# A change to a kernel

A Trainium2 kernel in raw Bass. Each change is traced through the code before it is run; then its result is given, and at the end why.

## The inputs

From the reference program:

~~~python
D_MODEL = 1024
BATCH = 1
SEQ = 1024
DEPTH = 1
DEC_BATCH = 8
DEC_SEQ = 1
PAST_LEN = 8192
PAGE_SIZE = 128
MIX_WIDTH = D_MODEL
HEAD_DIM = 64
RWKV_WIDTH = MIX_WIDTH // 2
RWKV_HEADS = RWKV_WIDTH // HEAD_DIM
RWKV_DECAY_LORA = 64
RWKV_A_LORA = 64
RWKV_GATE_LORA = 128
RWKV_GN_EPS = 64e-5
SWA_WIDTH = MIX_WIDTH - RWKV_WIDTH
SWA_HEADS = SWA_WIDTH // HEAD_DIM
SWA_KV_HEADS = 2
SWA_GROUP = SWA_HEADS // SWA_KV_HEADS
WINDOW = 128
ROPE_THETA = 10000.0
ATTN_SCALE = HEAD_DIM ** -0.5
D_FF = 2816
CONV_WIDTH = 3
NORM_EPS = 1e-6
MASK_VALUE = -1e30
RWKV_SIZES = (RWKV_WIDTH, RWKV_WIDTH, RWKV_WIDTH, RWKV_DECAY_LORA, RWKV_A_LORA, RWKV_GATE_LORA)
RWKV_COLS = sum(RWKV_SIZES)
SWA_SIZES = (SWA_WIDTH, SWA_KV_HEADS * HEAD_DIM, SWA_KV_HEADS * HEAD_DIM)
PROJ_COLS = RWKV_COLS + sum(SWA_SIZES)
kernel_name = 'hymba_rwkv7_swa_sink_convffn_step'
~~~

The reference program's inputs, by name, type and shape:

~~~text
x_prompt: float32 [1, 1024, 1024]
x_sample: float32 [8, 1, 1024]
state_rwkv_wkv: float32 [1, 8, 8, 64, 64]
state_rwkv_shift: float32 [1, 8, 1792]
cache_swa_k: float32 [1, 8, 128, 2, 64]
cache_swa_v: float32 [1, 8, 128, 2, 64]
state_ffn_conv: float32 [1, 8, 2, 5632]
c_prompt: float32 [1, 1024]
c_sample: float32 [8, 1024]
w_ada: float32 [1, 1024, 6144]
b_ada: float32 [1, 6144]
norm_pre_mix: float32 [1, 1024]
norm_post_mix: float32 [1, 1024]
norm_pre_ffn: float32 [1, 1024]
norm_post_ffn: float32 [1, 1024]
w_in: float32 [1, 1024, 2560]
rwkv_mu: float32 [1, 1792]
rwkv_w0: float32 [1, 512]
rwkv_w_up: float32 [1, 64, 512]
rwkv_a0: float32 [1, 512]
rwkv_a_up: float32 [1, 64, 512]
rwkv_g_up: float32 [1, 128, 512]
rwkv_k_k: float32 [1, 512]
rwkv_k_a: float32 [1, 512]
rwkv_r_k: float32 [1, 8, 64]
rwkv_ln_w: float32 [1, 512]
rwkv_ln_b: float32 [1, 512]
swa_sinks: float32 [1, 8]
w_out: float32 [1, 1024, 1024]
ffn_w_up: float32 [1, 1024, 5632]
ffn_conv_w: float32 [1, 3, 5632]
ffn_conv_b: float32 [1, 5632]
ffn_w_down: float32 [1, 2816, 1024]
~~~

## The kernel

This version passes the check below. Parts that the changes do not touch are left out, as marked.

~~~python
from contextlib import ExitStack
import numpy as np
import concourse.bass as bass
from concourse import mybir
F32 = mybir.dt.float32
F32R = mybir.dt.float32r
U32 = mybir.dt.uint32
BF16 = mybir.dt.bfloat16
ALU = mybir.AluOpType
ACT = mybir.ActivationFunctionType
AX = mybir.AxisListType
P = 128
D = 1024
KD = D // P
T = 1024
NS = 8
N = T + NS
SL = N // 3
HD = 64
RW = 512
NJ = RW // P
RC = 14
PC = 20
FF = 2816
FC = FF // P
CW = 3
C = 64
NCH = T // C
NT = T // P
PW = N + 2
PO = 2
# ... lines 32 to 36 left out
SCALE = HD ** -0.5
BLK = 16
# ... lines 39 to 43 left out
PARAMS = [("b_ada", 48), ("norm_pre_mix", 8), ("norm_post_mix", 8), ("norm_pre_ffn", 8),
# ... lines 45 to 48 left out
    at, n = {}, 0
    for name, width in table:
        at[name] = (n, n + width)
# ... lines 52 to 54 left out
PARAM_AT, PARAM_N = columns(PARAMS)
def build_program(nc, io):
    ctx = ExitStack()
    with ctx:
# ... lines 59 to 64 left out
        def place(names, at):
            out = []
            for name, shape, dt in names:
                out.append(sb(name, shape, dt, at))
                at += (int(np.prod(shape[1:])) * 4 + 31) // 32 * 32
            return out, at
# ... lines 71 to 82 left out
        (PT,), REM = place([("PT", [P, PC, PW], F32)], PT0)
        (xT,), _ = place([("xT", [P, KD, N], F32)], PT0 + 12 * PW * 4)
        (XS,), RING = place([("XS", [P, KD, 2, N], F32R)], REM)
# ... lines 86 to 102 stand in the diff
        (UNI, KB, Dm, DT, MP), at = place([
            ("UNI", [P, 7, NCH, C], F32), ("KB", [P, NCH, C], F32), ("Dm", [P, NCH, C], F32), ("DT", [P, NCH, C], F32),
# ... lines 105 to 108 left out
        VJ, VI, BN, KN, vTm, LT, MkT, KB, Dm, DT, MP = (x[:] for x in (VJ, VI, BN, KN, vTm, LT, MkT, KB, Dm, DT, MP))
        bT, NbT = (BN[:, 0], BN[:, 1]), (BN[:, 1], BN[:, 0])
        kTm, NkT = (KN[:, 0], KN[:, 1]), (KN[:, 1], KN[:, 0])
        Bx, Beta = EB[:, 0:N], EB[:, 0:T].rearrange("p (u c) -> p u c", c=C)
        diagonals = VJ.rearrange("p n (z u) c -> p (n z) (u c)", z=2)
        MdA, MdB = (diagonals[:, x].rearrange("p (c y) -> p c y", y=32) for x in (0, 1))
        (F0, F1), FB = place([("F0", [P, N], F32), ("F1", [P, N], F32)], at)
        (TE, DW, SMP), at = place([("TE", [P, BLK, 32], F32), ("DW", [P, BLK, BLK], F32),
            ("SMP", [P, NJ, 6, NS], F32)], FB)
        keep = nc.alloc_sbuf_tensor_at("keep", [P, T], BF16, offset=base + at)
        (V6, V32, Osm, sa), at = place([
            ("V6", [P, 6, HD], F32), ("V32", [P, 32], F32), ("Osm", [P, 32], F32), ("sa", [P, 32], F32)], at)
        assert at <= end - base
# ... lines 122 to 128 stand in the diff
            ("MO", [P, KD, N], F32), ("X2", [P, KD, N], F32), ("sqs", [P, N], F32), ("sq2", [P, 2, N], F32),
            ("rsC", [P, N], F32)], PT0)
# ... lines 131 to 139 left out
        (X1,), _ = place([("X1", [P, KD, N], F32)], REM)
# ... lines 141 to 147 left out
        def unit(f):
            return f[:, 0:T].rearrange("p (u c) -> p u c", c=C)
        ps = ctx.enter_context(nc.psum_tensor("ps", [P, 8, 512], F32))
# ... lines 151 to 153 left out
        def param(name, n):
            return par[:, PARAM_AT[name][0] + n:PARAM_AT[name][0] + n + 1]
        def params(name):
            return par[:, PARAM_AT[name][0]:PARAM_AT[name][1]]
        def slices(ap):
            return ap.rearrange("p (s t) -> p s t", s=3)
# ... lines 160 to 169 left out
        ones, ident, bones = const("ones"), const("ident"), const("headsum")
        (XG3,), _ = place([("XG3", [P, 3, N], F32)], REM + 5 * N * 4)
        XG = [XG3[:, 1], XG3[:, 2], XG3[:, 0], PT[:, 0, PO:PW]]
        (out_raw,), _ = place([("out_raw", [P, 2, D], F32)], RING + 6 * D * 4)
# ... lines 174 to 178 left out
        zeros_set, silu_c, ada_used, mod_ready = sem("zeros_set"), sem("silu_c"), sem("ada_used"), sem("mod_ready")
# ... lines 180 to 184 left out
        S = {}
# ... lines 186 to 197 left out
        ATT_AT = {step: n + 1 for n, step in enumerate(("keys_turned", "keys_out", "scored", "scores_out", "scores_turned", "probs", "probs_turned", "probs_out", "valued", "mixed"))}
# ... lines 199 to 202 left out
        QUARTERS = ("p1a", "p2a", "Q", "EO", "AR")
# ... lines 204 to 206 left out
        LAST = [(a.rstrip("0123456789"), int(a[len(a.rstrip("0123456789")):])) for a in (
# ... lines 208 to 211 left out
            "chain14 scale1 gate6 gate7 centre_samples0 square_samples0 shift1 chain15 gate8 var_samples0 gated1 rhi1 log_samples0 "
            "std_samples0 outer0 rlo0 scale2 outer1 shift2 gated2 rhi2 rlo1 scale_samples0 hi_samples0 rlo2 lo_samples0"
# ... lines 214 to 222 stand in the diff
                      ("p0", 1), ("chain", 6), ("p2a", 0), ("p2a", 1), ("chain", 7), ("mnk", 0), ("p2a", 2), ("p2a", 3),
                      ("chain", 8), ("mnk", 1), ("p2b", 0), ("chain", 9), ("p2b", 1), ("rate", 0), ("chain", 10), ("W1", 0),
# ... lines 225 to 230 left out
            of_chain = ("chain", "outer")
# ... lines 232 to 238 stand in the diff
                    if x == ("chain", 7):
# ... lines 240 to 247 left out
                pieces = out
# ... lines 249 to 275 left out
        def signal(name):
            return s(HOME[name])
        def nth(name, count):
            return s(HOME[name]), COUNTS[name][count - 1]
        def s(name):
            if name not in S:
                S[name] = sem(name)
            return S[name]
# ... lines 284 to 305 left out
        ADA_A, ADA_B = 16, 32
# ... lines 307 to 434 left out
        def _(pe):
            def ada_tile(n, bank, loads):
                pe.wait_ge(raw_in[n % 4], loads * 16)
                for x in range(2):
                    k = n % 4 * 2 + x
                    strip = slice(32 * (k % 4), 32 * (k % 4) + 32)
                    mm = nc.tensor.matmul(ps[strip, bank, :], cTs[:, k, :], raw[:, n % 4, x * 512:(x + 1) * 512],
                                          start=(k < 4), stop=(k >= 4))
                mm.then_inc(ada_used, 1)
            def ada_turn(g, bank, at):
                pe.wait_ge(s("ada_row"), g + 1)
                for i in range(4):
                    mm = nc.tensor.matmul(ps[:, bank, at + i * 9:at + i * 9 + 9], ada_row[:, i * P:(i + 1) * P],
                                          const("pick9"), start=True, stop=True)
                mm.then_inc(s("ada_turned"), 1)
# ... lines 450 to 489 left out
            def scores(i):
                lo = P if i == 0 else 0
                if i >= 1:
                    pe.wait_ge(s("masked"), 2 * i)
                for j in range(4):
                    for kv in range(2):
                        h = slice(HD * kv, HD * kv + HD)
                        mm = nc.tensor.matmul(ps[:, 2 * kv + j // 2, (j % 2) * 2 * P + lo:(j % 2 + 1) * 2 * P],
                                              PT[h, 14 + j, PO + i * P:PO + (i + 1) * P],
                                              PT[h, 18, PO + (i - 1) * P + lo:PO + (i + 1) * P], start=True, stop=True)
                        if j == 3:
                            mm.then_inc(s("scored"), 1)
            def turn_probs(u):
                i = u // 2
                pe.wait_ge(s("probs"), u + 1)
                if u >= 1:
                    pe.wait_ge(s("probs_turned"), u)
                for j in range(4):
                    for kt in range(2):
                        if i == 0 and kt == 0:
                            continue
                        mm = nc.tensor.transpose(ps[:, 4 + j // 2, ((j % 2) * 2 + kt) * P:((j % 2) * 2 + kt + 1) * P],
                                                 S4[:, u % 4, j, kt * P:(kt + 1) * P], ident)
                mm.then_inc(s("probs_turns"), 1)
            def values(i):
                pe.wait_ge(s("probs_turned"), 2 * i + 2)
                if i >= 1:
                    pe.wait_ge(s("mixed"), i)
                else:
                    pe.wait_ge(s("kvrow_ready"), 1)
                kts = (1,) if i == 0 else (0, 1)
                for j in range(4):
                    for kt in kts:
                        for kv in range(2):
                            mm = nc.tensor.matmul(ps[HD * kv:HD * kv + HD, 6, j * P:(j + 1) * P],
# ... lines 525 to 576 stand in the diff
                                          start=True, stop=True)
# ... lines 578 to 580 left out
            def piece_of(piece, j, x):
                half = x // 2 if piece in QUARTERS else x
                first = x % 2 == 0 or piece not in QUARTERS
                par, n = j % 2, half_count(j, half)
                chunks = range(4 * x, 4 * x + 4) if piece in QUARTERS else range(8 * x, 8 * x + 8)
                def unit_product(side, stationary, moving, crossed):
                    for c in chunks:
                        for g in range(2):
                            m = moving(HEADS[g], c)
                            w = m.shape[1] * (m.shape[2] if len(m.shape) == 3 else 1)
                            at = 256 * side + c % 8 // 2 * w
# ... lines 592 to 594 left out
                        mm.then_inc(signal(piece + "_mm"), 1)
# ... lines 596 to 604 stand in the diff
                    mm.then_inc(signal("p_decay"), 1)
                elif piece == "rate":
                    pe.wait_ge(*nth("sig_decay", j + 1))
# ... lines 608 to 610 left out
                    mm.then_inc(signal("p_rate"), 1)
                elif piece == "norm":
                    pe.wait_ge(*nth("sig_rate", j + 1))
                    pe.wait_ge(*nth("k_square", j + 1))
                    by_head_sum(4, F3).then_inc(signal("p_norm"), 1)
                elif piece == "bonus":
                    pe.wait_ge(*nth("k_floor", j + 1))
                    pe.wait_ge(*nth("rkk", j + 1))
# ... lines 619 to 624 stand in the diff
                                                  PT[HEADS[g], 8 + j, PO + c * C:PO + (c + 1) * C], ident[HEADS[g], HEADS[g]],
# ... lines 626 to 636 left out
                elif piece == "p1a":
                    if first:
                        pe.wait_ge(*nth("alpha", j + 1))
                        pe.wait_ge(*nth("beta", j + 1))
                        pe.wait_ge(*nth("ends_ready", j + 1))
# ... lines 642 to 648 stand in the diff
                    pe.wait_ge(*nth("low_out", n))
# ... lines 650 to 696 left out
                elif piece == "AR":
# ... lines 698 to 708 stand in the diff
                for h in HEADS:
                    mm = nc.tensor.matmul(ps[h, 7, 0:C], ET[h, place_of(c)], ident[h, h], start=True, stop=(c == 0))
# ... lines 711 to 777 left out
                nc.tensor.matmul(ps[:, 6, 0:NJ * NS], bones, SOUT, start=True, stop=True).then_inc(s("sample_norm"), 1)
# ... lines 779 to 785 stand in the diff
                    elif piece == "chain":
# ... lines 787 to 803 left out
            def mixed(k):
# ... lines 805 to 962 left out
        def _(act):
            mark = [0]
            def link(ins):
                mark[0] += 1
                ins.then_inc(act_step, 1)
                act.wait_ge(act_step, mark[0])
# ... lines 969 to 974 left out
            def ada_out(g, bank):
                act.wait_ge(ada_used, 4 * (g + 1))
                if g >= 1:
                    act.wait_ge(s("ada_turned"), g)
                nc.scalar.activation(ada_row[:], ps[:, bank, :], ACT.Copy).then_inc(s("ada_row"), 1)
# ... lines 980 to 1021 left out
            def exps(u):
                i = u // 2
                lo = P if i == 0 else 0
                act.wait_ge(s("maxed"), u + 1)
                for j in range(4):
                    nc.scalar.activation(S4[:, u % 4, j, lo:], S4[:, u % 4, j, lo:], ACT.Exp, bias=nm[:, u % 4, j:j + 1],
                                         accum_out=den[:, u % 4, j:j + 1])
                nc.scalar.activation(sk[:, u % 4, :], sk[:, u % 4, :], ACT.Exp).then_inc(s("exped"), 1)
            def move(u):
                i = u // 2
                act.wait_ge(s("probs_turns"), u + 1)
                if u >= 2:
                    act.wait_ge(s("valued"), i)
                kt = slice(1, 2) if i == 0 else slice(0, 2)
                nc.scalar.activation(PR[:, u % 2, :, kt, :],
                                     ps[:, 4:6, :].rearrange("p b (j k c) -> p (b j) k c", k=2, c=P)[:, :, kt, :],
                                     ACT.Copy).then_inc(s("probs_turned"), 1)
            def mixed_out(i):
                act.wait_ge(s("valued"), i + 1)
# ... lines 1041 to 1077 stand in the diff
                u = slice(8 * half, 8 * half + 8)
                side = const("side")
                if piece == "decay":
                    act.wait_ge(*nth("p_decay", j + 1))
                    if j >= 1:
# ... lines 1083 to 1107 stand in the diff
                    act.wait_ge(*nth("k_log", j + 1))
                    nc.scalar.activation(F3, F3, ACT.Exp, scale=-0.5).then_inc(signal("k_norm"), 1)
                elif piece == "expr":
                    act.wait_ge(*nth("scan", j + 1))
# ... lines 1112 to 1160 left out
                elif piece == "EO":
                    act.wait_ge(*nth("EO_mm", n))
                    if j >= 1:
                        act.wait_ge(s("state_mm"), NCH * j)
                    out = two_wide(half)
# ... lines 1166 to 1171 stand in the diff
                if j == NJ - 1:
                    act.wait_ge(s("mix_lo_r"), 1)
                nc.scalar.activation(XG[j], PT[:, j, PO:PW], ACT.Square).then_inc(s("gn_square"), 1)
# ... lines 1175 to 1197 left out
            def log_samples():
                act.wait_ge(s("sample_norm"), SAMPLE_AT["var"])
                nc.scalar.activation(SSTD, ps[:, 6, 0:NJ * NS].rearrange("p (j b) -> p j b", b=NS), ACT.Ln, bias=eps[:, 1:2],
                                     scale=1.0 / HD).then_inc(s("sample_norm"), 1)
# ... lines 1202 to 1208 left out
            def whi_out(n):
                if n < 2:
                    act.wait_ge(s("first_out"), 32)
                    if n == 1:
                        act.wait_ge(w_lo, PC + 1)
                    nc.scalar.activation(spl[:, n, 0], out_raw[:, n], ACT.Copy).then_inc(w_hi, 1)
                else:
# ... lines 1216 to 1222 stand in the diff
                    elif j == NJ:
                        if piece == "square":
# ... lines 1225 to 1379 left out
            for t in range(3):
# ... lines 1381 to 1385 left out
                nc.scalar.activation(Z[:, 1, THIRDS[t]], ps[:, 3 + t, 0:SL], ACT.Identity,
                                     bias=col(PARAM_AT["ffn_conv_b"][0], 2 * FC - 1),
                                     scale=col(PARAM_AT["ffn_conv_w"][0] + 2 * 2 * FC, 2 * FC - 1)).then_inc(s("third_out"), 1)
# ... lines 1389 to 1410 left out
        def _(pool):
            pool.wait_ge(proj_ready, PC)
            nc.gpsimd.memset(DW[:], 0.0).then_inc(s("d_zero"), 1)
            pool.wait_ge(s("d_zero"), 1)
            nc.gpsimd.memset(DW[:].rearrange("p r x -> p (r x)")[:, 0:BLK * BLK:BLK + 1], 1.0).then_inc(s("sets"), 1)
            nc.gpsimd.memset(keep[:], 1.0).then_inc(s("d_zero"), 1)
            pool.wait_ge(s("d_zero"), 2)
            nc.gpsimd.memset(keep[:, 0:T:C], 0.0).then_inc(s("sets"), 1)
# ... lines 1419 to 1425 stand in the diff
                pool.wait_ge(*nth("exp_r", j + 1))
                if j >= 2:
                    pool.wait_ge(s("state_ready"), NCH * (j - 1))
                nc.gpsimd.tensor_tensor(Aff[j % 2], const("eye").unsqueeze(1).broadcast_to([P, NCH, C]),
                                        R[j % 2][:, :, C - 1:C].broadcast_to([P, NCH, C]), ALU.mult).then_inc(s("aff"), 1)
# ... lines 1431 to 1449 left out
            for n in POOL_STEPS:
                if n == POOL_STEPS[0]:
                    pool.wait_ge(s("sample_step"), 1)
                    step = nc.gpsimd.tensor_tensor(sTmp, over_k(V32), over_v(2), ALU.mult)
                elif n == POOL_STEPS[1]:
                    pool.wait_ge(s("sample_step"), 2)
                    step = nc.gpsimd.tensor_tensor(sWKV, sWKV, sTmp, ALU.add)
                else:
                    pool.wait_ge(s("sample_step"), 3)
                    step = nc.gpsimd.tensor_tensor(sTmp, sWKV, over_v(4), ALU.mult)
# ... lines 1460 to 1507 left out
        def _(dve):
            mark, past = [0], [0]
            def link(ins):
                mark[0] += 1
                ins.then_inc(dve_step, 1)
                dve.wait_ge(dve_step, mark[0] + past[0])
# ... lines 1514 to 1527 left out
            def modulation(first, count, bank):
                dve.wait_ge(s("ada_turned"), (first + count) // 4)
                a = PARAM_AT["b_ada"][0] + first
                return nc.vector.tensor_tensor(mod[:, first:first + count, :],
                                               ps[:, bank, 0:count * 9].rearrange("p (n c) -> p n c", c=9),
                                               par[:, a:a + count].unsqueeze(2).broadcast_to([P, count, 9]), ALU.add)
# ... lines 1534 to 1597 left out
            def mask_max(u):
                i, kv, v, b = u // 2, u % 2, u % 4, u % 2
# ... lines 1600 to 1605 left out
                nc.vector.scalar_tensor_tensor(S4[:, v, :, lo:], sc, SCALE, win, ALU.mult, ALU.add).then_inc(s("masked"), 1)
# ... lines 1607 to 1611 left out
                nc.vector.tensor_scalar(nm[:, v], mx[:, v], -1.0, None, ALU.mult).then_inc(s("maxed"), 1)
            def normalise(u):
                i, v = u // 2, u % 4
                lo = P if i == 0 else 0
                dve.wait_ge(s("exped"), u + 1)
                link(nc.vector.tensor_tensor(den[:, v], den[:, v], sk[:, v], ALU.add))
                link(nc.vector.reciprocal(rd[:, v], den[:, v]))
# ... lines 1619 to 1653 stand in the diff
                return m[rows].unsqueeze(1).broadcast_to([rows.stop - rows.start, 8, C])
            def d_wait(j, k):
                dve.wait_ge(s("d_step"), j * D_STEPS + k)
            def piece_of(piece, j, x):
                half = x // 2 if piece in QUARTERS else x
                par, n = j % 2, half_count(j, half)
# ... lines 1660 to 1662 left out
                if piece == "scan":
                    dve.wait_ge(*nth("sig_decay", j + 1))
                    if j == 0:
                        dve.wait_ge(s("sets"), 2)
                    nc.vector.tensor_tensor_scan(F0[:, 0:T], keep[:], F0[:, 0:T], 0.0, ALU.mult, ALU.add
# ... lines 1668 to 1681 stand in the diff
                    dve.wait_ge(*nth("k_rate", j + 1))
                    link(nc.vector.scalar_tensor_tensor(F3, k, param("rwkv_k_k", j), F3, ALU.mult, ALU.mult))
                    nc.vector.tensor_tensor(F1[:], F1[:], F3, ALU.mult).then_inc(signal("kk"), 1)
                elif piece == "bonus":
                    dve.wait_ge(*nth("p_bonus", j + 1))
                    nc.vector.tensor_tensor(slices(k), ps[:, 4:7, 0:SL], slices(v), ALU.mult).then_inc(signal("bonus"), 1)
                elif piece == "alpha":
# ... lines 1689 to 1693 left out
                    nc.vector.tensor_scalar(Alpha[:, :, 0:1], unit(F3)[:, :, 0:1], -1.0, None, ALU.mult
                                            ).then_inc(signal("alpha"), 1)
                elif piece == "kappa":
# ... lines 1697 to 1703 stand in the diff
                elif piece == "ends":
                    dve.wait_ge(*nth("alpha", j + 1))
                    dve.wait_ge(s("aff"), j + 1)
                    nc.vector.tensor_tensor(R[par], unit(r), R[par], ALU.mult).then_inc(signal("ends_ready"), 1)
# ... lines 1708 to 1720 left out
                    nc.vector.tensor_tensor(MkT[:, u], two_wide(half)[:, :, 1 - par], all8(const("after")), ALU.mult
                                            ).then_inc(signal("mkt_out"), 1)
# ... lines 1723 to 1755 left out
                elif piece == "AR":
                    dve.wait_ge(*nth("AR_mm", n))
                    for z in range(2):
                        dst = AFF_R[par][:, :, 8 * half + z:8 * half + 8:2].rearrange("p x u c -> p u x c")
# ... lines 1760 to 1765 stand in the diff
                    dve.wait_ge(s("states_out"), 16 * j)
                nc.vector.tensor_copy(ST[:, c], ps[:, 7, 0:C]).then_inc(s("state_ready"), 1)
            def outer(j, half):
                first = C if half == 0 else 0
# ... lines 1770 to 1773 left out
            def sample(n):
# ... lines 1775 to 1792 left out
            def scale(j):
# ... lines 1794 to 1831 left out
            def low_out(n):
                dve.wait_ge(w_hi, PC + n + 1)
                if n < 2:
# ... lines 1835 to 1841 stand in the diff
                    elif piece == "update":
                        sample(x)
# ... lines 1844 to 2191 left out
~~~

## The check

Each version is built for the chip and then run in the instruction-level simulator with its race detector on. The run must end, and the outputs must be finite and agree with the reference within bounds. A version can fail by a data race, a semaphore race, a deadlock, NaN or inf, wrong values, a read of memory that it has not written, or a refusal by the build. The simulator fills memory that was never written with NaN and refuses most reads of bytes that still belong to an earlier tile.

## Change 1, to the kernel above

~~~diff
--- before.py
+++ after.py
@@ -86,17 +86,20 @@
         (raw, spl), TMP = place([("raw", [P, 4, D], F32), ("spl", [P, 2, 2, D], F32R)], RING)
         (rs,), _ = place([("rs", [P, N], F32)], TMP)
         (ada_row,), _ = place([("ada_row", [P, 512], F32)], TMP + 8 * N)
-        (S4, PR, VA, Kf, Vf, KTs, kvrow, sS, sP, sPT, mx, nm, sk, den, rd), at = place([
-            ("S4", [P, 4, 4, 2 * P], F32), ("PR", [P, 2, 4, 2, P], F32),
-            ("VA", [P, NT, P], F32), ("Kf", [P, NS, P], F32), ("Vf", [P, NS, P], F32), ("KTs", [P, NS, P], F32),
+        LOOP = REM + 4 * (N + 64)
+        (S4, PR, Kf, Vf, VA), at = place([
+            ("S4", [P, 4, 4, 2 * P], F32), ("PR", [P, 2, 4, 2, P], F32), ("Kf", [P, NS, P], F32), ("Vf", [P, NS, P], F32),
+            ("VA", [P, NT, P], F32)], LOOP)
+        (KTs,), at = place([("KTs", [P, NS, P], F32)], at + 4 * T)
+        (kvrow, sS, sP, sPT, mx, nm, sk, den, rd), at = place([
             ("kvrow", [NS, 2, P], F32), ("sS", [P, 64], F32), ("sP", [64, P], F32), ("sPT", [P, 64], F32),
             ("mx", [P, 4, 4], F32), ("nm", [P, 4, 4], F32), ("sk", [P, 4, 4], F32), ("den", [P, 4, 4], F32),
-            ("rd", [P, 4, 4], F32)], REM)
-        assert at <= RING, (at, RING)
+            ("rd", [P, 4, 4], F32)], at + 4 * (BLK * BLK + 64))
+        assert at <= RING - 3 * 4 * T, (at, RING)
         (dif,), _ = place([("dif", [P, 2, N], F32)], TMP)
         rope = PT[:, 10:12, PO:PW]
-        (VJ, EB, VI, BN, KN, vTm, LT, MkT, DA, dtmp), at = place([
-            ("VJ", [P, 2, NCH, C], F32), ("EB", [P, N + 64], F32), ("VI", [P, 2, NCH, C], F32), ("BN", [P, 2, NCH, C], F32),
+        (EB, VJ, VI, BN, KN, vTm, LT, MkT, DA, dtmp), at = place([
+            ("EB", [P, N + 64], F32), ("VJ", [P, 2, NCH, C], F32), ("VI", [P, 2, NCH, C], F32), ("BN", [P, 2, NCH, C], F32),
             ("KN", [P, 2, NCH, C], F32), ("vTm", [P, NCH, C], F32), ("LT", [P, NCH, C], F32), ("MkT", [P, NCH, C], F32),
             ("DA", [P, BLK, BLK], F32), ("dtmp", [P, 64], F32)], REM)
         assert at <= RING - 3 * 4 * T
@@ -122,7 +125,10 @@
         (sTmp,), at2 = place([("sTmp", [P, 32, HD], F32)], FB - 2 * 4 * N)
         assert at2 <= FB
         sTmp = sTmp[:]
-        F4, F3 = PT[:, 18, PO:PW], PT[:, 19, PO:PW]
+        F3 = PT[:, 19, PO:PW]
+        (F4_first,), _ = place([("F4_first", [P, N], F32)], RING + 5 * 4 * T)
+        def F4(j):
+            return F4_first[:] if j == 0 else PT[:, 18, PO:PW]
         SM48, OR = PT[0:48, 12, 0:RW], PT[0:NS, 12, RW:2 * RW]
         sWKV = PT[:, 18:20].rearrange("p c w -> p (c w)")[:, 0:32 * HD].rearrange("p (v k) -> p v k", k=HD)
         (MO, X2, sqs, sq2, rsC), at2 = place([
@@ -214,9 +220,8 @@
             ).split()]
         def order(j):
             if j < 0:
-                return [("decay", 0), ("sample", 0), ("rate", 0), ("sample", 1), ("norm", 0), ("floor", 0), ("root", 0), ("sample", 2), ("kf", 0),
-                        ("rkk", 0), ("sample", 3), ("kk", 0), ("bonus", 0), ("sample", 4), ("scan", 0), ("expr", 0), ("exps", 0),
-                        ("alpha", 0), ("kappa", 0), ("beta", 0), ("ends", 0)]
+                return [(x, 0) for x in ("decay", "scan", "rate", "kf", "norm", "floor", "rkk", "root", "kk", "bonus", "expr", "exps",
+                                         "alpha", "kappa", "beta", "ends")]
             pieces = [("p1a", 0), ("p1a", 1), ("chain", 0), ("p1a", 2), ("low", 0), ("chain", 1), ("p1a", 3), ("chain", 2),
                       ("nbt", 0), ("values", 0), ("chain", 3), ("low", 1), ("values", 1), ("turn", 0), ("turn", 1),
                       ("solve", 0), ("chain", 4), ("p1b", 0), ("p0", 0), ("nbt", 1), ("decay", 0), ("chain", 5), ("p1b", 1),
@@ -232,7 +237,9 @@
             if j == NJ:
                 return LAST
             if j == 0:
-                pieces = [x for x in pieces if x[0] not in of_chain]
+                pieces = [("sample", 0)] + [x for x in pieces if x[0] not in of_chain]
+                for n, behind in ((1, ("p1a", 1)), (2, ("p1a", 3)), (3, ("p0", 0)), (4, ("p0", 1))):
+                    pieces.insert(pieces.index(behind) + 1, ("sample", n))
             if j == NJ - 1:
                 out, n = [], 0
                 for x in pieces:
@@ -525,52 +532,6 @@
                                                   VA[:, i - 1 + kt, HD * kv:HD * kv + HD], PR[:, kv, j, kt, :],
                                                   start=(kt == kts[0]), stop=(kt == 1))
                 mm.then_inc(s("valued"), 1)
-            pe.wait_ge(mod_ready, 1)
-            scores(0)
-            for i in range(NT):
-                if i + 1 < NT:
-                    scores(i + 1)
-                g = ADA_A // 4 + i
-                if i >= 1:
-                    ada_turn(g - 1, 7, 0)
-                turn_probs(2 * i)
-                if i >= 1:
-                    pe.wait_ge(s("mod_added"), i)
-                for n in range(4 * i, 4 * i + 4):
-                    ada_tile(n, 7, (ADA_A + PC) // 4 + i + 1)
-                turn_probs(2 * i + 1)
-                values(i)
-            ada_turn((ADA_A + ADA_B) // 4 - 1, 7, 0)
-            def sample_attention(n):
-                if n == 0:
-                    pe.wait_ge(s("cache_in"), 32)
-                    pe.wait_ge(s("masked"), 2 * NT)
-                    for b in range(NS):
-                        mm = nc.tensor.transpose(ps[:, b // 4, (b % 4) * P:(b % 4 + 1) * P], Kf[:, b, :], ident)
-                    mm.then_inc(s("sample_att"), 1)
-                elif n == 1:
-                    pe.wait_ge(s("sample_att"), ATT_AT["keys_out"])
-                    for b in range(NS):
-                        for kv in range(2):
-                            h = slice(HD * kv, HD * kv + HD)
-                            mm = nc.tensor.matmul(ps[:, 2 + kv, b * 4:b * 4 + 4], KTs[h, b, :],
-                                                  PT[h, 14:18, PO + T + b], start=True, stop=True)
-                    mm.then_inc(s("sample_att"), 1)
-                elif n == 2:
-                    pe.wait_ge(s("sample_att"), ATT_AT["scores_out"])
-                    nc.tensor.transpose(ps[0:64, 0, 0:P], sS[:], ident).then_inc(s("sample_att"), 1)
-                elif n == 3:
-                    pe.wait_ge(s("sample_att"), ATT_AT["probs"])
-                    nc.tensor.transpose(ps[:, 2, 0:64], sP[:], ident[0:64, 0:64]).then_inc(s("sample_att"), 1)
-                elif n == 4:
-                    pe.wait_ge(s("sample_att"), ATT_AT["probs_out"])
-                    for b in range(NS):
-                        for kv in range(2):
-                            mm = nc.tensor.matmul(ps[HD * kv:HD * kv + HD, 1, b * 4:b * 4 + 4],
-                                                  Vf[:, b, HD * kv:HD * kv + HD], sPT[:, b * 8 + kv * 4:b * 8 + kv * 4 + 4],
-                                                  start=True, stop=True)
-                    mm.then_inc(s("sample_att"), 1)
-                    pe.wait_ge(s("sample_att"), ATT_AT["mixed"])
             def by_head_sum(bank, src):
                 for t in range(3):
                     mm = nc.tensor.matmul(ps[:, bank + t, 0:SL], bones, src[:, t * SL:(t + 1) * SL],
@@ -596,9 +557,10 @@
                 if piece == "decay":
                     if j == 0:
                         pe.wait_ge(s("tanh_w"), 1)
-                        pe.wait_ge(s("mixed"), NT)
                     else:
                         pe.wait_ge(*nth("v_tokens", j))
+                        if j == 1:
+                            pe.wait_ge(s("sample_att"), ATT_AT["probs"])
                     for t in range(3):
                         mm = nc.tensor.matmul(ps[:, 4 + t, 0:SL], lora[0:64, j * P:(j + 1) * P],
                                               PT[0:64, 12, PO + t * SL:PO + (t + 1) * SL], start=True, stop=True)
@@ -619,6 +581,8 @@
                     by_head_sum(4, Bx).then_inc(signal("p_bonus"), 1)
                 elif piece == "values":
                     pe.wait_ge(*nth("bonus", j + 1))
+                    if j == 0:
+                        pe.wait_ge(s("sample_att"), ATT_AT["keys_out"])
                     for c in chunks:
                         for g in range(2):
                             mm = nc.tensor.matmul(ps[HEADS[g ^ c % 2], 4 + c % 2, c // 2 * C:c // 2 * C + C],
@@ -642,7 +606,7 @@
                         if j >= 1:
                             pe.wait_ge(*nth("ar_out", n - 2))
                         else:
-                            pe.wait_ge(s("sample_att"), ATT_AT["mixed"])
+                            pe.wait_ge(s("masked"), 2 * NT)
                     unit_product(0, lambda h, c: Beta[h, c], lambda h, c: READS[par][h, :, c], 1)
                 elif piece == "p1b":
                     pe.wait_ge(s("aff"), j + 1)
@@ -698,11 +662,71 @@
                     if first:
                         pe.wait_ge(*nth("o_part", n))
                     unit_product(0, at_place(VJ[:, 0]), lambda h, c: BN[h, :, place_of(c)], 1)
+            FIRST = {1: ("decay", "sig_decay"), 2: ("rate", "sig_rate"), 3: ("norm", "k_floor"), 5: ("bonus", "bonus")}
+            def ada_tiles(i):
+                if i >= 1:
+                    pe.wait_ge(s("mod_added"), i)
+                for n in range(4 * i, 4 * i + 4):
+                    ada_tile(n, 7, (ADA_A + PC) // 4 + i + 1)
+            pe.wait_ge(mod_ready, 1)
+            scores(0)
+            for i in range(NT):
+                if i + 1 < NT:
+                    scores(i + 1)
+                g = ADA_A // 4 + i
+                if i >= 1:
+                    ada_turn(g - 1, 7, 0)
+                if i in FIRST:
+                    piece, taken = FIRST[i]
+                    pe.wait_ge(s("probs_turned"), 2 * i)
+                    pe.wait_ge(s("mixed"), i)
+                    piece_of(piece, 0, 0)
+                    ada_tiles(i)
+                    pe.wait_ge(*nth(taken, 1))
+                    turn_probs(2 * i)
+                else:
+                    turn_probs(2 * i)
+                    ada_tiles(i)
+                turn_probs(2 * i + 1)
+                values(i)
+            ada_turn((ADA_A + ADA_B) // 4 - 1, 7, 0)
+            def sample_attention(n):
+                if n == 0:
+                    pe.wait_ge(s("cache_in"), 32)
+                    for b in range(NS):
+                        mm = nc.tensor.transpose(ps[:, 4 + b // 4, (b % 4) * P:(b % 4 + 1) * P], Kf[:, b, :], ident)
+                    mm.then_inc(s("sample_att"), 1)
+                elif n == 1:
+                    pe.wait_ge(s("sample_att"), ATT_AT["keys_out"])
+                    pe.wait_ge(s("mixed"), NT)
+                    for b in range(NS):
+                        for kv in range(2):
+                            h = slice(HD * kv, HD * kv + HD)
+                            mm = nc.tensor.matmul(ps[:, 6, kv * 32 + b * 4:kv * 32 + b * 4 + 4], KTs[h, b, :],
+                                                  PT[h, 14:18, PO + T + b], start=True, stop=True)
+                    mm.then_inc(s("sample_att"), 1)
+                elif n == 2:
+                    pe.wait_ge(s("sample_att"), ATT_AT["scores_out"])
+                    nc.tensor.transpose(ps[0:64, 6, 0:P], sS[:], ident).then_inc(s("sample_att"), 1)
+                elif n == 3:
+                    pe.wait_ge(s("sample_att"), ATT_AT["probs"])
+                    pe.wait_ge(s("mod_added"), ADA_B // 4)
+                    nc.tensor.transpose(ps[:, 7, 0:64], sP[:], ident[0:64, 0:64]).then_inc(s("sample_att"), 1)
+                elif n == 4:
+                    pe.wait_ge(s("sample_att"), ATT_AT["probs_out"])
+                    for b in range(NS):
+                        for kv in range(2):
+                            mm = nc.tensor.matmul(ps[HD * kv:HD * kv + HD, 7, b * 4:b * 4 + 4],
+                                                  Vf[:, b, HD * kv:HD * kv + HD], sPT[:, b * 8 + kv * 4:b * 8 + kv * 4 + 4],
+                                                  start=True, stop=True)
+                    mm.then_inc(s("sample_att"), 1)
             def chain(j, c):
                 if c == 0:
                     pe.wait_ge(*nth("e_out", 2 * j + 2))
                     if j >= 1:
                         pe.wait_ge(s("o_done"), 2 * j)
+                    else:
+                        pe.wait_ge(s("sample_att"), ATT_AT["mixed"])
                 elif c == 1:
                     pe.wait_ge(*nth("ar_out", 2 * j + 2))
                 pe.wait_ge(s("state_ready"), NCH * j + c)
@@ -779,7 +803,7 @@
             def var_samples():
                 pe.wait_ge(s("sample_norm"), SAMPLE_AT["square"])
                 nc.tensor.matmul(ps[:, 6, 0:NJ * NS], bones, SSTD, start=True, stop=True).then_inc(s("sample_norm"), 1)
-            for j in range(-1, NJ + 1):
+            for j in range(NJ + 1):
                 for piece, x in order(j):
                     if piece == "sample":
                         sample_attention(x)
@@ -1041,37 +1065,6 @@
                 nc.scalar.activation(PT[:, 14:18, PO + i * P:PO + (i + 1) * P],
                                      ps[:, 6, :].rearrange("p (j c) -> p j c", c=P),
                                      ACT.Copy).then_inc(s("mixed"), 1)
-            exps(0)
-            exps(1)
-            for i in range(NT):
-                move(2 * i)
-                if i + 1 < NT:
-                    exps(2 * i + 2)
-                move(2 * i + 1)
-                if i + 1 < NT:
-                    exps(2 * i + 3)
-                ada_out(ADA_A // 4 + i, 7)
-                mixed_out(i)
-            def sample_attention(n):
-                if n == 0:
-                    act.wait_ge(s("sample_att"), ATT_AT["keys_turned"])
-                    nc.scalar.activation(KTs[:], ps[:, 0:2, :].rearrange("p b (i c) -> p (b i) c", c=P),
-                                         ACT.Copy).then_inc(s("sample_att"), 1)
-                elif n == 1:
-                    act.wait_ge(s("sample_att"), ATT_AT["scored"])
-                    nc.scalar.activation(sS[:].rearrange("p (b v g) -> p v b g", v=2, g=4),
-                                         ps[:, 2:4, 0:32].rearrange("p v (b g) -> p v b g", g=4), ACT.Copy).then_inc(s("sample_att"), 1)
-                elif n == 2:
-                    act.wait_ge(s("s_maxed"), 1)
-                    nc.scalar.activation(sP[:], sP[:], ACT.Exp, bias=nm[0:64, 0, 0:1], accum_out=den[0:64, 0, 0:1])
-                    nc.scalar.activation(sk[0:64, 0, 0:1], sk[0:64, 0, 0:1], ACT.Exp).then_inc(s("s_exped"), 1)
-                elif n == 3:
-                    act.wait_ge(s("sample_att"), ATT_AT["probs_turned"])
-                    nc.scalar.activation(sPT[:], ps[:, 2, 0:64], ACT.Copy).then_inc(s("sample_att"), 1)
-                elif n == 4:
-                    act.wait_ge(s("sample_att"), ATT_AT["valued"])
-                    nc.scalar.activation(PT[:, 14:18, PO + T:PW], ps[:, 1, 0:32].rearrange("p (b j) -> p j b", j=4),
-                                         ACT.Copy).then_inc(s("sample_att"), 1)
             def piece_of(piece, j, x):
                 half = x // 2 if piece in QUARTERS else x
                 par, n = j % 2, half_count(j, half)
@@ -1083,25 +1076,32 @@
                         act.wait_ge(*nth("exps", j))
                     nc.scalar.activation(slices(F0[:]), ps[:, 4:7, 0:SL], ACT.Sigmoid, bias=param("rwkv_w0", j)
                                          ).then_inc(signal("sig_decay"), 1)
+                elif piece == "rate" and x == 1:
+                    act.wait_ge(*nth("p_rate", j + 1))
+                    nc.scalar.activation(slices(F1[:]), ps[:, 4:7, 0:SL], ACT.Sigmoid, bias=param("rwkv_a0", j)
+                                         ).then_inc(signal("sig_rate"), 1)
                 elif piece == "rate":
-                    act.wait_ge(*nth("p_rate", j + 1))
                     if j >= 1:
+                        act.wait_ge(*nth("p_rate", j + 1))
                         act.wait_ge(*nth("beta", j))
                         act.wait_ge(*nth("alpha", j))
                         act.wait_ge(s("smp_ready"), j)
+                        nc.scalar.activation(slices(F1[:]), ps[:, 4:7, 0:SL], ACT.Sigmoid, bias=param("rwkv_a0", j)
+                                             ).then_inc(signal("sig_rate"), 1)
                     else:
                         act.wait_ge(s("kvp_out"), 16)
                         act.wait_ge(s("sc_ready"), 1)
-                    nc.scalar.activation(slices(F1[:]), ps[:, 4:7, 0:SL], ACT.Sigmoid, bias=param("rwkv_a0", j)
-                                         ).then_inc(signal("sig_rate"), 1)
                     nc.scalar.activation(F3, PT[:, 4 + j, PO:PW], ACT.Square, scale=param("rwkv_k_k", j)
                                          ).then_inc(signal("k_square"), 1)
                     act.wait_ge(*nth("sig_rate", j + 1))
-                    nc.scalar.activation(F4, F1[:], ACT.Identity, bias=sc_mod[:, j:j + 1], scale=param("rwkv_k_a", j)
+                    nc.scalar.activation(F4(j), F1[:], ACT.Identity, bias=sc_mod[:, j:j + 1], scale=param("rwkv_k_a", j)
                                          ).then_inc(signal("k_rate"), 1)
                 elif piece == "floor":
-                    act.wait_ge(*nth("p_norm", j + 1))
-                    nc.scalar.activation(slices(F3), ps[:, 4:7, 0:SL], ACT.Relu, bias=eps[:, 3:4]).then_inc(signal("k_floor"), 1)
+                    if x != 2:
+                        act.wait_ge(*nth("p_norm", j + 1))
+                        nc.scalar.activation(slices(F3), ps[:, 4:7, 0:SL], ACT.Relu, bias=eps[:, 3:4]).then_inc(signal("k_floor"), 1)
+                    if x == 1:
+                        return
                     act.wait_ge(*nth("k_floor", j + 1))
                     nc.scalar.activation(F3, F3, ACT.Ln, bias=eps[:, 2:3], scale=1.0).then_inc(signal("k_log"), 1)
                 elif piece == "root":
@@ -1166,6 +1166,45 @@
                     nc.scalar.activation(ET[:, u], out[:, :, par], ACT.Copy).then_inc(signal("e_out"), 1)
                     o = PT[:, 8 + j, PO + half * 512:PO + half * 512 + 512].rearrange("p (u z c) -> p z u c", z=2, c=C)
                     nc.scalar.activation(o, by_parity(out[:, :, 1 - par]), ACT.Copy).then_inc(signal("o_part"), 1)
+            FIRST = {1: [("decay", 1)], 2: [("rate", 1), ("rate", 2)], 3: [("floor", 1), ("floor", 2)],
+                     4: [("root", 2), ("expr", 2)], 5: [("exps", 2)]}
+            def first(i, part):
+                for piece, x in FIRST.get(i, []):
+                    if x == part:
+                        piece_of(piece, 0, x)
+            exps(0)
+            exps(1)
+            for i in range(NT):
+                first(i, 1)
+                move(2 * i)
+                if i + 1 < NT:
+                    exps(2 * i + 2)
+                first(i, 2)
+                move(2 * i + 1)
+                if i + 1 < NT:
+                    exps(2 * i + 3)
+                ada_out(ADA_A // 4 + i, 7)
+                mixed_out(i)
+            def sample_attention(n):
+                if n == 0:
+                    act.wait_ge(s("sample_att"), ATT_AT["keys_turned"])
+                    nc.scalar.activation(KTs[:], ps[:, 4:6, :].rearrange("p b (i c) -> p (b i) c", c=P),
+                                         ACT.Copy).then_inc(s("sample_att"), 1)
+                elif n == 1:
+                    act.wait_ge(s("sample_att"), ATT_AT["scored"])
+                    nc.scalar.activation(sS[:].rearrange("p (b v g) -> p v b g", v=2, g=4),
+                                         ps[:, 6, 0:64].rearrange("p (v b g) -> p v b g", v=2, g=4), ACT.Copy).then_inc(s("sample_att"), 1)
+                elif n == 2:
+                    act.wait_ge(s("s_maxed"), 1)
+                    nc.scalar.activation(sP[:], sP[:], ACT.Exp, bias=nm[0:64, 0, 0:1], accum_out=den[0:64, 0, 0:1])
+                    nc.scalar.activation(sk[0:64, 0, 0:1], sk[0:64, 0, 0:1], ACT.Exp).then_inc(s("s_exped"), 1)
+                elif n == 3:
+                    act.wait_ge(s("sample_att"), ATT_AT["probs_turned"])
+                    nc.scalar.activation(sPT[:], ps[:, 7, 0:64], ACT.Copy).then_inc(s("sample_att"), 1)
+                elif n == 4:
+                    act.wait_ge(s("sample_att"), ATT_AT["valued"])
+                    nc.scalar.activation(PT[:, 14:18, PO + T:PW], ps[:, 7, 0:32].rearrange("p (b j) -> p j b", j=4),
+                                         ACT.Copy).then_inc(s("sample_att"), 1)
             VAR_SET = (1, 0, 1, 1)
             def gn_square(j):
                 act.wait_ge(s("centred"), j + 1)
@@ -1216,7 +1255,7 @@
                     early = 1 if n % 4 < 2 else 0
                     act.wait_ge(raw_in[n % 4], ((ADA_A + ADA_B + PC + n) // 4 + 1 - early) * 16)
                     whi(n % 2, n % 4)
-            for j in range(-1, NJ + 1):
+            for j in range(NJ + 1):
                 for piece, x in order(j):
                     if piece == "sample":
                         sample_attention(x)
@@ -1419,7 +1458,7 @@
             def small_copies(j):
                 pool.wait_ge(*nth("kf", j + 1))
                 pool.wait_ge(*nth("kk", j + 1))
-                for n, src in ((0, F3), (2, F4), (3, F1), (4, PT[:, j, PO:PW]), (5, PT[:, 8 + j, PO:PW])):
+                for n, src in ((0, F3), (2, F4(j)), (3, F1), (4, PT[:, j, PO:PW]), (5, PT[:, 8 + j, PO:PW])):
                     ins = nc.gpsimd.tensor_copy(SMP[:, j, n, :], src[:, T:N])
                 ins.then_inc(s("smp_ready"), 1)
             def whole_decay(j):
@@ -1619,35 +1658,6 @@
                 nc.vector.tensor_tensor(S4[:, v, :, lo:], S4[:, v, :, lo:],
                                         rd[:, v].unsqueeze(2).broadcast_to([P, 4, 2 * P - lo]),
                                         ALU.mult).then_inc(s("probs"), 1)
-            mask_max(0)
-            mask_max(1)
-            for i in range(NT):
-                if i >= 1:
-                    modulation(ADA_A + 4 * i - 4, 4, 7).then_inc(s("mod_added"), 1)
-                normalise(2 * i)
-                if i + 1 < NT:
-                    mask_max(2 * i + 2)
-                normalise(2 * i + 1)
-                if i + 1 < NT:
-                    mask_max(2 * i + 3)
-            modulation(ADA_A + ADA_B - 4, 4, 7).then_inc(s("mod_added"), 1)
-            dve.wait_ge(s("mod_added"), ADA_B // 4)
-            nc.vector.tensor_scalar(sc_mod[:], params("rwkv_k_a"), -1.0, 1.0, ALU.mult, ALU.add).then_inc(s("sc_ready"), 1)
-            def sample_attention(n):
-                if n == 2:
-                    dve.wait_ge(s("sample_att"), ATT_AT["scores_turned"])
-                    link(nc.vector.tensor_scalar(sP[:], ps[0:64, 0, 0:P], SCALE, None, ALU.mult))
-                    link(nc.vector.tensor_reduce(mx[0:64, 0, 0:1], sP[:], AX.X, ALU.max))
-                    srow = par[0:64, PARAM_AT["sink_rows"][0]:PARAM_AT["sink_rows"][1]]
-                    link(nc.vector.tensor_tensor(mx[0:64, 0, 0:1], mx[0:64, 0, 0:1], srow, ALU.max))
-                    link(nc.vector.tensor_tensor(sk[0:64, 0, 0:1], srow, mx[0:64, 0, 0:1], ALU.subtract))
-                    nc.vector.tensor_scalar(nm[0:64, 0, 0:1], mx[0:64, 0, 0:1], -1.0, None, ALU.mult).then_inc(s("s_maxed"), 1)
-                    dve.wait_ge(s("s_exped"), 1)
-                    link(nc.vector.tensor_tensor(den[0:64, 0, 0:1], den[0:64, 0, 0:1], sk[0:64, 0, 0:1], ALU.add))
-                    link(nc.vector.reciprocal(rd[0:64, 0, 0:1], den[0:64, 0, 0:1]))
-                    nc.vector.tensor_scalar(sP[:], sP[:], rd[0:64, 0, 0:1], None, ALU.mult).then_inc(s("sample_att"), 1)
-                elif n == 4:
-                    dve.wait_ge(s("sample_att"), ATT_AT["mixed"])
             def unit(f):
                 return f[:, 0:T].rearrange("p (u c) -> p u c", c=C)
             def all8(m, rows=slice(0, P)):
@@ -1668,14 +1678,12 @@
                                                  ).then_inc(signal("scan"), 1)
                 elif piece == "kf":
                     dve.wait_ge(*nth("k_rate", j + 1))
-                    nc.vector.tensor_tensor(F4, F4, k, ALU.mult).then_inc(signal("kf"), 1)
+                    nc.vector.tensor_tensor(F4(j), F4(j), k, ALU.mult).then_inc(signal("kf"), 1)
                 elif piece == "rkk":
                     dve.wait_ge(*nth("kf", j + 1))
-                    if j == 0:
-                        dve.wait_ge(s("mixed"), NT)
-                    else:
+                    if j >= 1:
                         dve.wait_ge(*nth("p1b_mm", 2 * j))
-                    nc.vector.scalar_tensor_tensor(Bx, r, param("rwkv_r_k", j), F4, ALU.mult, ALU.mult
+                    nc.vector.scalar_tensor_tensor(Bx, r, param("rwkv_r_k", j), F4(j), ALU.mult, ALU.mult
                                                    ).then_inc(signal("rkk"), 1)
                 elif piece == "kk":
                     dve.wait_ge(*nth("k_norm", j + 1))
@@ -1697,7 +1705,7 @@
                     dve.wait_ge(*nth("exps", j + 1))
                     if j >= 1:
                         dve.wait_ge(*nth("p2b_mm", 2 * j))
-                    nc.vector.tensor_tensor(KB, unit(F4), Beta, ALU.mult).then_inc(signal("kappa"), 1)
+                    nc.vector.tensor_tensor(KB, unit(F4(j)), Beta, ALU.mult).then_inc(signal("kappa"), 1)
                 elif piece == "beta":
                     dve.wait_ge(*nth("kappa", j + 1))
                     nc.vector.tensor_tensor(Beta, unit(F1), Beta, ALU.mult).then_inc(signal("beta"), 1)
@@ -1760,6 +1768,39 @@
                         ins = nc.vector.tensor_tensor(dst, ps[:, 2 * half + z, :].rearrange("p (u x s) -> p u x s", x=2, s=C), dst,
                                                       ALU.add)
                     ins.then_inc(signal("ar_out"), 1)
+            nc.vector.tensor_scalar(sc_mod[:], params("rwkv_k_a"), -1.0, 1.0, ALU.mult, ALU.add).then_inc(s("sc_ready"), 1)
+            FIRST = {1: ["scan"], 2: ["kf"], 3: ["rkk"], 4: ["kk"], 5: ["alpha"], 6: ["kappa", "beta"], 7: ["ends"]}
+            mask_max(0)
+            mask_max(1)
+            for i in range(NT):
+                if i >= 1:
+                    modulation(ADA_A + 4 * i - 4, 4, 7).then_inc(s("mod_added"), 1)
+                if i == 5:
+                    piece_of("bonus", 0, 0)
+                normalise(2 * i)
+                if i + 1 < NT:
+                    mask_max(2 * i + 2)
+                normalise(2 * i + 1)
+                if i + 1 < NT:
+                    mask_max(2 * i + 3)
+                for piece in FIRST.get(i, []):
+                    piece_of(piece, 0, 0)
+            modulation(ADA_A + ADA_B - 4, 4, 7).then_inc(s("mod_added"), 1)
+            dve.wait_ge(s("mod_added"), ADA_B // 4)
+            def sample_attention(n):
+                if n == 2:
+                    dve.wait_ge(s("sample_att"), ATT_AT["scores_turned"])
+                    link(nc.vector.tensor_scalar(sP[:], ps[0:64, 6, 0:P], SCALE, None, ALU.mult))
+                    link(nc.vector.tensor_reduce(mx[0:64, 0, 0:1], sP[:], AX.X, ALU.max))
+                    srow = par[0:64, PARAM_AT["sink_rows"][0]:PARAM_AT["sink_rows"][1]]
+                    link(nc.vector.tensor_tensor(mx[0:64, 0, 0:1], mx[0:64, 0, 0:1], srow, ALU.max))
+                    link(nc.vector.tensor_tensor(sk[0:64, 0, 0:1], srow, mx[0:64, 0, 0:1], ALU.subtract))
+                    nc.vector.tensor_scalar(nm[0:64, 0, 0:1], mx[0:64, 0, 0:1], -1.0, None, ALU.mult).then_inc(s("s_maxed"), 1)
+                elif n == 3:
+                    dve.wait_ge(s("s_exped"), 1)
+                    link(nc.vector.tensor_tensor(den[0:64, 0, 0:1], den[0:64, 0, 0:1], sk[0:64, 0, 0:1], ALU.add))
+                    link(nc.vector.reciprocal(rd[0:64, 0, 0:1], den[0:64, 0, 0:1]))
+                    nc.vector.tensor_scalar(sP[:], sP[:], rd[0:64, 0, 0:1], None, ALU.mult).then_inc(s("sample_att"), 1)
             def chain(j, c):
                 dve.wait_ge(s("state_mm"), j * NCH + c + 1)
                 if c == 0 and j >= 1:
@@ -1835,7 +1876,7 @@
                     nc.vector.tensor_tensor(spl[:, n, 1], out_raw[:, n], spl[:, n, 0].bitcast(F32), ALU.subtract).then_inc(w_lo, 1)
                 else:
                     w_low(n % 2, n % 4).then_inc(w_lo, 1)
-            for j in range(-1, NJ + 1):
+            for j in range(NJ + 1):
                 for piece, x in order(j):
                     if piece == "sample":
                         sample_attention(x)
~~~

### Trace

1. The hunks in order.
- Layout: attention buffers start at LOOP, with holes; EB comes first; the limit tightens by 3·4·T.
- `F4` becomes `F4(j)`: for j=0 a new buffer at RING+20480.
- `order(-1)` loses its samples; `order(0)` gains five.
- PE: decay, values and p1a waits change. Group 0 pieces enter the attention loop on banks 4-6. Sample attention moves to banks 4-7. chain(0,0) waits for `mixed`.
- ACT: rate and floor split; a FIRST table; new sample banks.
- Pool: `F4(j)`.
- DVE: `rkk` loses a wait, FIRST table, sample step 2 split into 2 and 3.
- All three final loops start at 0.

2. Space. XS takes 8·2·1032·4 = 66048, so RING = REM+66048 and the limit is REM+53760. LOOP = REM+4384. S4 ends at 20768, PR 28960, Kf 33056, Vf 37152, VA 41248; a hole reaches 45344; KTs ends 49440; the hole of 1280 reaches 50720; kvrow 1024, sS 256, sP 512, sPT 256 and five of 64 end at 53088. It fits. The second layout is EB to 4384, VJ 12576, VI 20768, BN 28960, KN 37152, vTm 41248, LT 45344, MkT 49440, DA 50464, dtmp 50720.

3. Overlays that result: S4 = VJ+VI, PR = BN, Kf = KN[:,0], Vf = KN[:,1], VA = vTm, KTs = MkT. EB, LT, DA and dtmp share no byte with a live attention buffer. So `rkk` writing Bx at i=3 no longer needs `mixed`; its removal closes on the layout.

4. Does F4_first collide? It spans RING+20480 to RING+24608, 32 bytes beyond a 4096 slot. raw ends at RING+16384; spl is projection data, and `ada_tile` reads only raw. out_raw starts at RING+24576, so 32 bytes are shared. If UNI starts at RING-12288 (as the limit suggests; the start line is left out), Dm is RING+20480 and DT RING+24576, so F4_first sits on Dm and eight words of DT. out_raw is then reused only once DT is finished. Those eight words are read by Pool `small_copies(0)`. DVE `ends` waits `aff` from Pool, and p1a waits `ends_ready`. Pool queues are strict FIFO according to the Trainium skill's TensorE page (per core), and an instruction completes when all eight cores finish, so an earlier small copy is covered if it precedes `whole_decay`; that order is in left-out lines.

5. Do group 0 writes hit raw while ada tiles still load? R[0], Aff[0] and Alpha need three slots, and 3·4·T bytes lie below RING. Their slot assignment is left out. KB at RING+16384 is above raw. F0 and F1 plausibly sit at TMP to TMP+8N and ada_row at TMP+8N, just past them.

6. Semaphore counts. `nth` relies on the order list. ACT: i=1 sig_decay; i=2 sig_rate, k_square, k_rate; i=3 k_floor, k_log; i=4 k_norm, expr; i=5 exps. DVE: scan, kf, rkk, kk, bonus (i=5, before normalise), alpha, kappa, beta, ends. PE: decay, rate, norm, bonus. Each is the new list filtered to its engine. Rate with x=2 skips the sigmoid for j=0; floor with x=1 returns after Relu; no signal is doubled.

7. PE at i=1: waits `probs_turned` 2 and `mixed` 1, so banks 4,5 were read by move(1) and bank 6 by mixed_out(0). Decay writes 4-6. ada_tiles(1) waits `mod_added` 1, which DVE posts first at i=1. PE then waits sig_decay; ACT runs first(1,1) before move(2). turn_probs(2) overwrites only after that read. No cycle.

8. i=2: p_rate needs sig_decay; ACT does sig_rate, then move(4), which needs normalise(4); exps(6) needs mask_max(6), both before DVE `kf`. First(2,2) then gives k_rate, so `kf` is satisfied. F3 = PT 19 is overwritten after `kvp_out`; scores read PT 18, which F4_first spares. For `values`, the v data is in VA.

9. i=3 and i=4: norm waits k_square, ACT floor reads 4-6, PE waits k_floor. DVE rkk needs kf. At i=4 `kk` waits k_norm, behind move(8) and exps(10), whose DVE inputs precede. i=5: PE bonus needs k_floor and rkk, both earlier. DVE does modulation, then bonus. ada_tiles(5) needs `mod_added` 5, posted before bonus. scores(6) needs masked 12, done at i=4. ACT exps(j=0) follows move(10), which PE permits only after bonus, hence after Bx was read. i=7: ends waits aff, from exp_r at i=4. No cycle.

10. Sample attention banks. Step 0 writes 4,5 after values(7), which waited `probs_turned` 16. Step 1 writes bank 6 after `mixed` 8, columns 0-63; ACT reads `(v b g)`, matching kv·32+b·4. Step 2 writes bank 6 after scores_out. Step 3 writes bank 7 after `mod_added` 8, the last DVE read. Step 4 rewrites bank 7 after probs_out. chain(0,0), the next bank 7 writer, waits `mixed`. decay(1) uses 4-6 after `probs`, past the DVE read. p1a(0) in banks 0-3 waits masked 16, the last read of scores. values(0) in 4,5 waits keys_out.

11. Do `low`, `turn`, `solve` or `nbt` write bank 6 while the sample step uses it? Their lines are left out. The printed pieces for 4-6 all got a wait; no printed line shows a conflict.

12. Overlays in group 0. KN[:,0] is written from `p2b`, after PE passed keys_out in values. Vf is KN[:,1], i.e. NkT for par 0, whose name matches piece `mnk`, after (p0,1) and so after step 4. BN and VJ follow PE's last PR and S4 reads. MkT shares bytes with KTs, last read by PE at step 1 after (p1a,1); its writer's piece name is left out. Multiplying the k products, it fits `mnk`, well after step 1.

13. Sample order: PE step 2 needs ACT step 1; PE step 3 needs DVE step 3, placed after (p0,0), whose products PE issued; DVE step 3 needs s_exped from ACT step 2, placed after (p1a,3). `sample_att` climbs 1 to 10 with each incrementer waiting for its predecessor. All terminate. sc_mod now runs before the loop and reads only par; ACT waits sc_ready.

14. Weighed: no printed line fails. The riskiest access is F4_first running 32 bytes into its neighbour, closed by `ends` waiting `aff` and p1a waiting `ends_ready`, given Pool order. The unseen lines of low and turn and the UNI slots remain the residual risk, the likeliest failure being a race. The forecast is a pass.

Verdict before the run: it passes the check (chance of passing: 77 in 100).

### Result

The version failed with a data race.

~~~text
PsumBankConflict: PSUM bank conflict (core 0): PE WRITE(ps) and the earlier PE WRITE(ps) both use PSUM bank 6, partitions 0-31, and nothing orders them: the earlier instruction is PE instruction #1938 and engine PE is only synchronized with PE instructions through #1921. PSUM collision: two Tensor Engine matmuls from different row tiles (stationary operands at SBUF partitions 0 and 64, tiling mode 64x128) write the same PSUM bank quadrant (partitions 0-127 and 0-127) without ordering. The PE array runs different row tiles of one tiling mode concurrently; on trn2 this is NRT error 1004 (PSUM_COLLISION) at 4 or more fp32 columns per matmul and silently wrong sums at 1-2 columns.
Prior Instruction I-2666 :  PE Matmult wait:S[mixed]>=8 out=[dt.float32@ps_set+3072:[[4096, 128], [1, 4]]] in=[dt.float32@PT_64_set+15502:[[20680, 64], [1034, 4]], dt.float32@KTs_76_set:[[1024, 64], [1, 128]]] start_tensor_calc=True stop_tensor_calc=True tile_size=(64, 128) tile_position=(0, 0) 
Current Instruction I-2667 :  PE Matmult out=[dt.float32@ps_set+3104:[[4096, 128], [1, 4]]] in=[dt.float32@PT_64_set+1339022:[[20680, 64], [1034, 4]], dt.float32@KTs_76_set+65536:[[1024, 64], [1, 128]]] start_tensor_calc=True stop_tensor_calc=True tile_size=(64, 128) tile_position=(64, 0) 
~~~

## Trying a fix

The message names two PE matmuls, I-2666 and I-2667. Both belong to sample attention step 1. The first has KTs on partitions 0-63 and tile position (0, 0), and writes `ps` at element 3072, column 0 of bank 6. The second has KTs on partitions 64-127 and tile position (64, 0), and writes at 3104, column 32 of bank 6. Each output covers all 128 partitions, so two row tiles share every quadrant of one bank with only queue order between them. The line `ps[:, 6, kv * 32 + b * 4:...]` set this off; the old line used bank `2 + kv`. A repair can give each `kv` its own bank or complete one before the other. Bank 7 fits: its last printed reader before this step is the final `modulation`, and steps 3 and 4 already use it later. Step 1 then has to wait for `mod_added`. The other printed pairs of row tiles with no wait between them use separate banks or partitions.

~~~diff
--- before.py
+++ after.py
@@ -700,8 +700,9 @@
                     pe.wait_ge(s("sample_att"), ATT_AT["keys_out"])
                     pe.wait_ge(s("mixed"), NT)
+                    pe.wait_ge(s("mod_added"), ADA_B // 4)
                     for b in range(NS):
                         for kv in range(2):
                             h = slice(HD * kv, HD * kv + HD)
-                            mm = nc.tensor.matmul(ps[:, 6, kv * 32 + b * 4:kv * 32 + b * 4 + 4], KTs[h, b, :],
+                            mm = nc.tensor.matmul(ps[:, 6 + kv, b * 4:b * 4 + 4], KTs[h, b, :],
                                                   PT[h, 14:18, PO + T + b], start=True, stop=True)
                     mm.then_inc(s("sample_att"), 1)
@@ -1194,5 +1195,5 @@
                     act.wait_ge(s("sample_att"), ATT_AT["scored"])
                     nc.scalar.activation(sS[:].rearrange("p (b v g) -> p v b g", v=2, g=4),
-                                         ps[:, 6, 0:64].rearrange("p (v b g) -> p v b g", v=2, g=4), ACT.Copy).then_inc(s("sample_att"), 1)
+                                         ps[:, 6:8, 0:32].rearrange("p v (b g) -> p v b g", g=4), ACT.Copy).then_inc(s("sample_att"), 1)
                 elif n == 2:
                     act.wait_ge(s("s_maxed"), 1)
~~~

The two row tiles now write banks 6 and 7, and ACT reads the same 32 columns of each in the same order. Bank 7 is free once `mod_added` is 8. DVE posts that right after `ends`, which the earlier p1a already awaited, and the last `ada_turn` precedes it on PE, so no cycle arises. Steps 2 to 4 stay ordered through `sample_att`. The remaining risk is a second fault in left-out lines, such as those of `turn` and `solve`, or in the overlaid buffers. Chance of passing: 70 in 100.

The patched version passed the check.

The run confirms that two banks remove the conflict and that the `mod_added` wait causes no deadlock; the patched version was not run on a chip. The patch cures the fault and keeps the change. It gives up only the freedom of sample step 1 to start before the final `modulation` has read bank 7. The same wait in step 3 is now redundant and could go. No run tested a hunk alone.

## Why change 1 failed

The Trainium skill's PSUM page decides it: matmuls of different row tiles may not write the same quadrant of 32 partitions of one bank at the same time. Disjoint columns do not help, and queue order does not separate matmuls that run concurrently. In the first kernel `ps[:, 2 + kv, b * 4:b * 4 + 4]` gave each row tile its own bank. A chip would be harmed: each output is four fp32 columns wide, the width from which the skill reports error 1004.

The trace in hindsight. Step 10 misses the fault. Its sentence is true as far as it goes: "Step 1 writes bank 6 after `mixed` 8, columns 0-63; ACT reads `(v b g)`, matching kv·32+b·4". It checked the bank against earlier users and the column arithmetic against the reader, but did not compare the matmuls of the loop with each other. The partition slice `h` beside the bank index showed two row tiles, and the removed line `ps[:, 2 + kv, ...]`, like `ps[:, 2 * kv + j // 2, ...]` in `scores`, kept kv in the bank index.

Step 14's "no printed line fails" is false, and so is the forecast of a pass drawn from it: the conflicting matmul is a printed line of the diff. Step 11's "no printed line shows a conflict" overlooks the same line, which conflicts with itself in bank 6. Step 14 also names F4_first's 32 bytes as the riskiest access; the patched version keeps that buffer and passed the check. Step 2's sums recount correctly. Step 13's chain of `sample_att` holds: each incrementer waits on the count before its own, DVE's through the `scores_turned` wait in its sample step 2.

To carry over. When a change moves matmul outputs between PSUM banks, list for each pair of matmuls with no wait between them the operands' start partitions, the output bank and the output partitions: different row tiles of one tiling mode need different banks or different 32-partition quadrants of a bank (or an ordering wait or an explicit drain), even for disjoint columns. The piece `values` shows the second form: in each bank its two row tiles write separate `HEADS` partitions.
